# A change to a kernel

A Trainium2 kernel in Tile. Each change is traced through the code before it is run; then its result is given, and at the end why.

## The inputs

From the reference program:

~~~python
D_MODEL = 2048
BATCH = 1
SEQ = 256
DEPTH = 1
GRID_W = 64
CTX_LEN = 256
EPS = 1e-6
A_WIDTH = D_MODEL // 2
A_HEAD = 64
A_HEADS = A_WIDTH // A_HEAD
A_DECAY_RANK = 64
A_ICLR_RANK = 64
A_LN_EPS = 64e-5
B_WIDTH = D_MODEL // 2
B_HEADS = 4
B_KEY = B_WIDTH // 2
B_DK = B_KEY // B_HEADS
B_DV = B_WIDTH // B_HEADS
B_GATE_RANK = 16
B_GATE_NORM = 16.0
B_CHUNK = 64
IN_SIZES = (3 * A_WIDTH, A_WIDTH, 2 * A_DECAY_RANK, 2 * A_ICLR_RANK,
            B_KEY, B_KEY, B_WIDTH, B_WIDTH, 2 * B_GATE_RANK, D_MODEL, D_MODEL)
P_IN = 3 * A_WIDTH + A_WIDTH + 2 * A_DECAY_RANK + 2 * A_ICLR_RANK + 2 * B_KEY + 2 * B_WIDTH + 2 * B_GATE_RANK + 2 * D_MODEL
kernel_name = "hybrid_rwkv7_gla_gated_dit_layer"
_first_inputs = setup_inputs
_narrow_inputs = setup_inputs
~~~

The reference program's inputs, by name, type and shape:

~~~text
x: float32 [1, 256, 2048]
c: float32 [1, 2048]
ctx: float32 [1, 256, 2048]
c_ctx: float32 [2048]
w_mod: float32 [1, 2048, 6144]
b_mod: float32 [1, 6144]
norm_g: float32 [1, 2048]
w_in: float32 [1, 2048, 11552]
conv_w: float32 [1, 3, 3, 3072]
a_w0: float32 [1, 2, 1024]
a_w2: float32 [1, 2, 64, 1024]
a_a0: float32 [1, 2, 1024]
a_a2: float32 [1, 2, 64, 1024]
a_k_k: float32 [1, 1024]
a_k_a: float32 [1, 1024]
a_r_k: float32 [1, 16, 64]
a_lnx_g: float32 [1, 1024]
a_lnx_b: float32 [1, 1024]
b_gk_w2: float32 [1, 2, 16, 512]
b_gk_b: float32 [1, 2, 512]
b_norm_g: float32 [1, 256]
w_a: float32 [1, 1024, 2048]
w_b: float32 [1, 1024, 2048]
w_out: float32 [1, 2048, 2048]
final_g: float32 [2048]
~~~

## The kernel

This version passes the check below. Parts that the changes do not touch are left out, as marked.

~~~python
from contextlib import ExitStack
import concourse.bass as bass
import concourse.tile as tile
from concourse import mybir
from concourse.masks import make_identity
F32 = mybir.dt.float32
F32R = mybir.dt.float32r
BF = mybir.dt.bfloat16
I32 = mybir.dt.int32
AF = mybir.ActivationFunctionType
OP = mybir.AluOpType
AX = mybir.AxisListType
PSUM = bass.MemoryType.PSUM
D = 2048
P = 128
KT = D // P
C_R, C_K, C_V, C_ZA, C_LW, C_LA = 0, 1024, 2048, 3072, 4096, 4224
C_Q, C_KB, C_VB, C_ZB, C_LG, C_GA, C_GB = 4352, 4864, 5376, 6400, 7424, 7456, 9504
KDEC = 0.6065306597126334 * 0.5
PAR = {}
# ... lines 21 to 28 left out
        per = 0
# ... lines 30 to 58 left out
class Claim:
    def __init__(self, group, shape, name, *deps):
        self.group, self.shape, self.name, self.deps = group, shape, name, deps
class Issue:
# ... lines 63 to 67 left out
        self.at, self.rd, self.rings, self.free_at, self.tracks = {}, {}, {}, {}, []
# ... lines 69 to 77 left out
    def box(ap):
        st, n = ap.ap[0]
        p0, c0 = divmod(ap.offset, st) if st else (0, ap.offset)
# ... lines 81 to 150 left out
    def tile(self, pool, shape, dt, name, tag, bufs):
        r = self.rings.setdefault((pool.name, tag), [])
        x = pool.tile(shape, dt, name=name, tag=tag, bufs=bufs)
        if len(r) >= bufs:
            self.free_at[x.tensor.name] = self.rd.get(r[-bufs], 0.0)
        r.append(x.tensor.name)
        return x
    def keep(self, x):
        self.kept[x.tensor.name] = {}
        return x
    def bank(self, group):
# ... lines 162 to 170 left out
    def rel(self, x):
        nm = x.tensor.name
        b = self.bank_of.pop(nm)
        self.busy.discard(b)
        self.bank_free[b] = self.rd.get(nm, 0.0)
    def spawn(self, prio, gen, name=""):
        self.n += 1
        tr = [prio, self.n, gen, None, name, 0.0, None]
        self.tracks.append(tr)
        self.tracks.sort(key=lambda x: (x[0]() if callable(x[0]) else x[0], x[1]))
        self.step(tr, None)
# ... lines 182 to 249 left out
        self.__dict__.update(iss=iss, eng=eng, key=key, lazy=lazy)
# ... lines 251 to 262 left out
        self.iss, self.pool, self.name = iss, pool, pool.name
    def tile(self, shape, dt, name, tag=None, bufs=1):
        if tag is None:
            return self.pool.tile(shape, dt, name=name)
        return self.iss.tile(self.pool, shape, dt, name, tag, bufs)
# ... lines 268 to 272 left out
def hybrid_layer(tc, a, out):
    nc = tc.nc
    es = ExitStack()
    with es:
        es.enter_context(tc.manual_schedule())
        cp = es.enter_context(tc.tile_pool(name="const", bufs=1))
        ps = es.enter_context(tc.tile_pool(name="ps", bufs=1, space=PSUM))
        wp = es.enter_context(tc.tile_pool(name="w", bufs=1))
        dp = es.enter_context(tc.tile_pool(name="spill", bufs=1, space=bass.MemoryType.DRAM))
# ... lines 282 to 289 stand in the diff
        DV, AC, PO, PE, DM = (Eng(iss, e, k, True) for e, k in engs)
        w_in = a["w_in"][0]
        w_mod = a["w_mod"][0]
        CTX, LAT, ALL = slice(0, 256), slice(256, 512), slice(0, 512)
        hes = ExitStack()
        hp = Pool(iss, hes.enter_context(tc.tile_pool(name="h", bufs=1, side="right")))
        hH = hp.tile([P, KT, 512], F32R, name="hH")
        hL = hp.tile([P, KT, 512], F32R, name="hL")
# ... lines 298 to 300 left out
        groups = [names[:4], names[4:], "c0", "c1"]
# ... lines 302 to 308 left out
        sp = Pool(iss, ses.enter_context(tc.tile_pool(name="start", bufs=1)))
# ... lines 310 to 312 left out
        def load_vec(g, col):
            st = sp.tile([P, P], F32, name="vst", tag="vst", bufs=4)
            n, c0 = 0, col
# ... lines 316 to 330 left out
        def load_x(tt):
            xt = sp.tile([P, D], F32, name="xt", tag="xt", bufs=4)
            src = a["ctx"][0] if tt < 2 else a["x"][0]
            Q.dma_start(xt, src[(tt % 2) * P:(tt % 2) * P + P, :])
            xts.append(xt)
# ... lines 336 to 338 left out
        for x in later:
            Q.dma_start(*x)
        later.clear()
        wms = []
        KGROUPS = [(k, 2) for k in range(0, KT, 2)]
        wm_order = [(P * b0, nk * P, r) for k0, nk in KGROUPS for b0 in (k0, 16 + k0) for r in range(2 * nk)]
        def load_wm():
# ... lines 346 to 353 stand in the diff
        for tt in range(2, 4):
            load_x(tt)
        for g in groups[1:]:
            col = load_vec(g, col)
        for _ in range(6):
            load_wm()
        ident = cp.tile([P, P], F32, name="ident")
        make_identity(nc, ident)
        J = sp.tile([P, 64], F32, name="J")
        K = sp.tile([P, 64], F32, name="K")
        m_ab = cp.tile([P, 2, 2, 64], F32, name="m_ab")
        m_r = cp.tile([P, 2, 2, 64], F32, name="m_r")
        m_g = hp.tile([P, 2, 64], F32, name="m_g")
        bo = cp.tile([P, P], F32, name="bo")
        G.memset(bo, 0.0)
# ... lines 369 to 388 left out
        def vec_block(k):
            st, n, c0 = vst[k]
            pt = yield Claim("gg", [P, P], "vpt", st)
# ... lines 392 to 446 left out
        jobs = []
        state = {}
        class Job:
            def __init__(self, src, chunks, accs, mm, done, gate=None, half_gate=None, take=None, skip=False, hold=None):
                self.src, self.chunks, self.accs, self.mm, self.done = src, chunks, accs, mm, done
                self.gate, self.half_gate = gate, half_gate
                self.take, self.skip, self.hold = take, skip, hold
                self.pos, self.tiles, self.left = 0, None, 2 * len(chunks)
        halves = []
        st = {"job": None, "raws": 0}
# ... lines 457 to 476 left out
        iss.dbg = dbg
# ... lines 478 to 543 left out
        def add_cm(src, c0, which, sl, prio, fn, take=None, skip=False, bank="acc"):
# ... lines 545 to 559 left out
        DONE = set()
        xT = sp.tile([P, KT, 512], F32, name="xT")
        def norm_track():
# ... lines 563 to 567 left out
            rs = yield from rsqrt(sp, ss, [P, 4], "rx")
            for q in range(4):
                for tt in range(4):
                    iss.spawn(2, flip_track(q, tt, rs), "flip")
        def flip_track(q, tt, rs):
            x = xts[tt][:, 512 * q:512 * q + 512]
            yield DV.tensor_scalar(x, x, rs[:, tt:tt + 1], None, op0=OP.mult)
            pt = yield Claim("xp", [P, 4, P], "xpt", x)
            yield [PE.transpose(pt[:, k, :], x[:, k * P:k * P + P], ident) for k in range(4)]
            yield (AC.copy if (q + tt) % 4 else DV.tensor_copy)(xT[:, 4 * q:4 * q + 4, tt * P:tt * P + P], pt)
            rel(pt)
            DONE.add(("x", q, tt))
        def mod_track():
            yield lambda: "cs" in DONE
# ... lines 582 to 604 stand in the diff
            pm = yield Claim(group, [P, nk, 2], "pm", gv)
            yield [PE.matmul(pm[:, j, :], gv[:, j * P:j * P + P], w, start=True, stop=True) for j in range(nk)]
            yield DV.tensor_tensor(modv[:, b0:b0 + nk, :], pm, vv("b_mod", b0, nk)[:, :, None].to_broadcast([P, nk, 2]),
                                   op=OP.add)
            rel(pm)
            DONE.add(("mod", b0))
        def apply_track():
            for k0, nk in KGROUPS:
                yield lambda: ("mod", k0) in DONE and ("mod", 16 + k0) in DONE and all(("x", k0 // 4, t) in DONE for t in range(4))
                sc = sp.tile([P, 4, 2], F32, name="sc", tag="sc", bufs=2)[:, 0:nk, :]
                yield DV.scalar_tensor_tensor(sc, modv[:, 16 + k0:16 + k0 + nk, :], 1.0,
                                              vv("norm_g", k0, nk)[:, :, None].to_broadcast([P, nk, 2]),
# ... lines 617 to 674 left out
        def tg_track(acc, j, i):
# ... lines 676 to 679 left out
            rel(acc)
            yield DM.dma_start(tgs[j][i], tg)
            S_tg.n += 1
# ... lines 683 to 689 stand in the diff
                    Q.dma_start(w2p[32 * g + 16 * d:32 * g + 16 * d + 16, d, :], a["b_gk_w2"][0, d][:, P * h:P * h + P])
            ge = gp.tile([P, 2, 512], F32, name="ge", tag="ge", bufs=1)
            gm = gp.tile([P, 2, 512], F32, name="gm", tag="gm", bufs=1)
            for d in range(2):
                pg = yield Claim("gg", [P, 512], "pgk", gl["lg"], w2p)
                yield PE.matmul(pg, w2p[:, d, :], gl["lg"], start=True, stop=True)
                b = vv("b_gk_b", 4 * d + h)
                yield AC.activation(ge[:, d, :], pg, AF.Abs, bias=b)
                yield DV.tensor_scalar(gm[:, d, :], pg, b, 0.0, op0=OP.add, op1=OP.min)
                rel(pg)
# ... lines 700 to 704 left out
        def gla_track(h, gp):
# ... lines 706 to 709 left out
            for d in range(2):
                gi = gm[:, d, :]
# ... lines 712 to 727 left out
                bt = gp.tile([P, 4], F32, name="bt", tag="bt", bufs=2)
# ... lines 729 to 778 left out
            at = gp.tile([P, 2, 64], F32, name="at", tag="at", bufs=1)
            yield DV.tensor_tensor(at, am[:, :, 0, :], am[:, :, 1, :], op=OP.add)
            ons = []
            for tt in range(2):
# ... lines 783 to 793 left out
                on = gp.tile([P, 256], F32, name="on", tag="on", bufs=2)
# ... lines 795 to 800 left out
                ons.append(on)
            DONE.add(("gla1", h))
            for j in range(2):
                yield lambda: ("b", 2 * h + j) in szs
                pT = yield Claim("gg", [P, 2, P], "pT", *ons)
                yield [PE.transpose(pT[:, tt, :], ons[tt][:, j * P:j * P + P], ident) for tt in range(2)]
# ... lines 807 to 809 left out
                rel(pT)
                yield DM.dma_start(yb[:, 2 * h + j, :], sz)
                S_sz.n += 1
# ... lines 813 to 823 stand in the diff
                yield b[i:i + n]
        def ch(ap):
# ... lines 826 to 831 stand in the diff
            wl = fp.tile([P, 2, 2, P], F32, name="wl", tag="wl", bufs=1)
            for i, nm in enumerate(("a_w2", "a_a2")):
                for hf in range(2):
                    Q.dma_start(wl[half(hf), i], a[nm][0][:, :, P * p:P * p + P].rearrange("d r c -> r d c"))
# ... lines 836 to 838 left out
            yield [PO.tensor_tensor(wL[half(d)], wl[half(d), :, d, :], wH[half(d), :, d, :], op=OP.subtract) for d in range(2)]
            def low_rank(o, i, d):
                return [PE.matmul(o, wH[:, i, d, :], low[:, i, d, :], start=True, stop=False),
                        PE.matmul(o, wL[half(d), i, :], low[half(d), i, d, :], start=False, stop=True)]
            kc = fp.tile([P, 512], F32, name="kc", tag="kc", bufs=1)
            Q.dma_start(kc, kv[p][0])
            ar = RW["ar"]
            sq = iss.tile(fp, [P, 512], F32, "sq", "t0", 2)
            yield AC.activation(sq, kc, AF.Square, scale=vv("a_k_k", p))
            pq = yield Claim("g3", [P, 512], "pq", sq)
            yield PE.matmul(pq, bo, sq, start=True, stop=True)
            rs = iss.tile(fp, [P, 512], F32, "rs", "t0", 2)
            yield [AC.activation(rs, pq, AF.Ln, bias=e12), AC.activation(rs, rs, AF.Exp, scale=-0.5)]
            rel(pq)
# ... lines 853 to 859 stand in the diff
                dr = slice(64 * d, 64 * d + 64)
                pw = yield Claim("g3", [P, 512], "pw", wL, wH)
                yield low_rank(pw, 0, d)
# ... lines 863 to 865 left out
                pal = yield Claim("g3", [P, 512], "pal", wL, wH)
                yield low_rank(pal, 1, d)
                yield DV.tensor_scalar(tw, tw, 1.0, None, op0=OP.add)
                C = iss.tile(fp, [P, 512], F32, "C", "C", 1)
                yield chunk_cumsum(C, tw, d == 1)
# ... lines 871 to 880 left out
                yield [AC.activation(inc, ch(C), AF.Exp, scale=-KDEC), AC.activation(C, C, AF.Exp, scale=KDEC)]
                t1 = iss.tile(fp, [P, 512], F32, "t1", "t2", 1)
                yield DV.scalar_tensor_tensor(t1, ta, 1.0, kn, op0=OP.add, op1=OP.mult)
                for g in range(2):
                    e4 = end[:, 4 * g:4 * g + 4]
# ... lines 886 to 911 stand in the diff
        def bv_track(p, xp, rc, rk):
            k0 = rk
            yield DV.scalar_tensor_tensor(rk, rc, vv("a_r_k", p), k0, op0=OP.mult, op1=OP.mult)
            S_rc.n += 1
            yield lambda: (p < 2 or ("post", p - 2) in DONE) and ("vc", p) in DONE
            vc = RW["vc", p]
            pb = yield Claim("g3", [P, 256], "pb", rk)
            yield PE.matmul(pb, bo, rk, start=True, stop=True)
            bv = xp.tile([P, 256], F32, name="bv", tag="bv", bufs=2)
            yield DV.tensor_tensor(bv, pb, vc[:, LAT], op=OP.mult)
            rel(pb)
            RW[p]["bv"] = bv
            DONE.add(("bv", p))
            DONE.add(("fe", p))
        def v_track(p, fp):
            yield lambda: p == 0 or ("vdone", p - 1) in DONE and ("bv", p - 1) in DONE
# ... lines 928 to 997 stand in the diff
                tm = fp.tile([P, 256], F32, name="tm", tag="tm", bufs=PAR.get("tmb", 2))
                tv = tm[hs, 0:n * j].rearrange("p (a b) -> p a b", b=j)
                yield PO.tensor_tensor(tv, M[:, j + 1:32, j:j + 1].to_broadcast([64, n, j]),
                                       M[:, j:j + 1, 0:j].to_broadcast([64, n, j]), op=OP.mult)
# ... lines 1002 to 1004 left out
            pH = yield Claim("g3", [P, 16, 32], "pH", Lin)
            hq = int(PAR.get("hq", 16))
            for u in range(0, 16, hq):
                yield [PE.matmul(pH[q, u + x, :], RW["GMo"][q, u + x, :], RW["Lin"][q, u + x, :], start=True, stop=True,
                                 tile_position=(q.start, q.start)) for x in range(hq) for q in qs]
            yield AC.copy(GMo, pH[hs])
            rel(pH)
            W = RW["Lin"].rearrange("p a b -> p (a b)").rearrange("p (i u) -> p u i", u=32)
            yield DV.transpose(W[hs].rearrange("p u i -> p i u"), M)
            pZ = yield Claim("g3", [P, 16, 32], "pZ", GMo, Lin)
            for u in range(0, 16, hq):
                yield [PE.matmul(pZ[64 * hd:64 * hd + 32, u + x, :], RW["GMo"][qs[hd], u + x, :], W[qs[hd], 16 + u + x, :],
                                 start=True, stop=True, tile_position=(qs[hd].start, 64 * hd)) for x in range(hq) for hd in range(2)]
            yield lambda: p < 2 or ("sc1", p - 2) in DONE
            for hd in range(2):
                for blk in range(2):
                    r = slice(64 * hd + 32 * blk, 64 * hd + 32 * blk + 32)
                    yield (DV.tensor_copy if hd else AC.copy)(Z[r, :, 32 * blk:32 * blk + 32], W[qs[hd], 16 * blk:16 * blk + 16, :])
                yield (DV.tensor_copy if hd else AC.copy)(Z[64 * hd:64 * hd + 32, :, 32:64], pZ[64 * hd:64 * hd + 32])
            rel(pZ)
            s["Z"] = Z
# ... lines 1026 to 1061 stand in the diff
                if i == 4:
                    pY = yield Claim("py", [P, 4, 64], "pY")
# ... lines 1064 to 1078 stand in the diff
                rel(p1)
                pU = [None, None]
                for hd in range(2):
# ... lines 1082 to 1088 stand in the diff
                yield [PE.matmul(pS[half(hd), d, :], BK[:, hd, i, d, :], UV[:, i, d, hd, :], start=True, stop=True)
                       for d, hd in DH]
                if i >= 4:
                    yield [PE.matmul(pY[half(hd), chunk(i, d) - 4, :], GMr[:, hd, i - 4, d, :], UV[:, i, d, hd, :],
                                     start=False, stop=i == 7, skip_group_check=True) for d, hd in DH]
                Sn = xp.tile([P, 2, 64], F32, name="Sn", tag="Sn", bufs=2)
                if i == 0:
                    yield [DV.tensor_scalar(Sn[:, d, :], pS[:, d, :], Dt[:, i, d:d + 1], None, op0=OP.mult) for d in range(2)]
                else:
                    yield [DV.scalar_tensor_tensor(Sn[:, d, :], pS[:, d, :], Dt[:, i, d:d + 1], SD[:, d, :],
                                                   op0=OP.mult, op1=OP.add) for d in range(2)]
                rel(pS)
# ... lines 1101 to 1107 stand in the diff
            yield DV.tensor_reduce(mu, pY, axis=AX.X, op=OP.add)
            yield DV.tensor_scalar(mu, mu, 1.0 / 64, None, op0=OP.mult)
            xc = xp.tile([P, 4, 64], F32, name="xc", tag="xc", bufs=1)
            yield DV.tensor_tensor(xc, pY, mu[:, :, None].to_broadcast([P, 4, 64]), op=OP.subtract)
            rel(pY)
            xq = xp.tile([P, 4, 64], F32, name="xq", tag="yt", bufs=1)
            DONE.add(("sc", p))
            yield AC.activation(xq, xc, AF.Square)
            var = xp.tile([P, 4], F32, name="var", tag="var", bufs=2)
            yield DV.tensor_reduce(var, xq, axis=AX.X, op=OP.add)
            yield DV.tensor_scalar(var, var, 1.0 / 64, 64e-5, op0=OP.mult, op1=OP.add)
            rl = yield from rsqrt(xp, var, [P, 4], "rl")
            yield DV.tensor_tensor(xc, xc, rl[:, :, None].to_broadcast([P, 4, 64]), op=OP.mult)
            yield lambda: ("a", p) in szs and ("fe", p) in DONE
            pt = yield Claim("g3", [P, 4, 64], "pyt", xc)
# ... lines 1123 to 1126 left out
            yield AC.activation(yt, pt.rearrange("p c t -> p (c t)"), AF.Identity, scale=vv("a_lnx_g", p),
                                bias=vv("a_lnx_b", p))
            rel(pt)
            yield DV.tensor_tensor(yt, yt, s["bv"], op=OP.add)
            yield DV.scalar_tensor_tensor(yt, yt, 0.5, sz, op0=OP.mult, op1=OP.mult)
            S_sz.n += 1
            if p < 7:
                yield DM.dma_start(ya[p], yt)
            else:
                yield from y_split(0, 7, 1, yt[:, None, :])
            DONE.add(("post", p))
        def y_split(i, k, n, y):
            H, L = mg["yH", i][:, k:k + n, :], mg["yL", i][:, k:k + n, :]
            yield AC.copy(H, y)
# ... lines 1141 to 1147 stand in the diff
                kk = k0 + k
                for j in range(H.shape[2] // P):
                    cc = slice(P * j, P * j + P)
                    yield three(ts[j0 + j], kk, False, H[:, k, cc], L[:, k, cc], hH[:, kk, :], hL[:, kk, :],
# ... lines 1152 to 1161 stand in the diff
            def g(acc):
                yield fn(acc)
                rel(acc)
# ... lines 1165 to 1170 stand in the diff
            for d in range(2):
                dr = slice(64 * d, 64 * d + 64)
                yield AC.copy(low[dr, i, d, :], t[dr])
                yield DV.tensor_sub(low[64 - 64 * d:128 - 64 * d, i, d, :], t[dr], low[dr, i, d, :])
            DONE.add(("low", i))
        add_cm(w_in, C_LW, "h", ALL, 5, lambda acc: low_track(acc, 0), bank="s2")
        add_cm(w_in, C_LA, "h", ALL, 5, lambda acc: low_track(acc, 1), bank="s2")
        def lg_track(gp):
            wg = gp.tile([P, 2, 512], F32, name="wg", tag="ge", bufs=1)[:, 0, :].rearrange("p (k c) -> p k c", c=32)
            yield DM.dma_start(wg, w_in[:, C_LG:C_LG + 32].rearrange("(k p) c -> p k c", p=P))
            pg = yield Claim("gg", [P, 512], "plg", wg)
            for k in range(0, KT, 4):
                for x in (hH, hL):
                    yield [PE.matmul(pg[32 * g:32 * g + 32, :], wg[:, k + g, :], x[:, k + g, :].bitcast(F32),
# ... lines 1185 to 1227 left out
        def gate_track():
            def load(i):
                n, k = divmod(i, KT)
                gw.append(pools["gla"].tile([P, 512], F32, name="gw", tag="gw", bufs=2))
# ... lines 1232 to 1304 left out
        OUT = [(0, 512), (512, 512), (1024, 512), (1536, 256), (1792, 256)]
        def add_out(n):
            c0, w = OUT[n]
# ... lines 1308 to 1328 left out
        def out_track(n, i, acc):
            mp = mg["p2"]
            c0, w = OUT[n]
# ... lines 1332 to 1353 left out
        lp = Pool(iss, es.enter_context(tc.tile_pool(name="hlat", bufs=1, reuse_waits="tile")))
        low = lp.tile([P, 2, 2, 512], F32R, name="low")
# ... lines 1356 to 1359 left out
        pools["com"] = Pool(iss, es.enter_context(tc.tile_pool(name="com", bufs=1, reuse_waits="tile")))
        S_kv.n = 2
        ges = ExitStack()
        gp = pools["gla"] = Pool(iss, ges.enter_context(tc.tile_pool(name="gla", bufs=1, reuse_waits="tile")))
# ... lines 1364 to 1373 left out
        gl["lg"] = gp.tile([P, 512], F32, name="lg")
        gl["ones"] = one2[:, 0:1].to_broadcast([P, 256])
        iss.spawn(3, lg_track(gp), "lg")
        for h in range(4):
            iss.spawn(3, gk_track(h, gp), f"gk{h}")
            iss.spawn(4, gla_track(h, gp), f"gla{h}")
        iss.run(lambda: all(("kv", p, j) in DONE for p in range(8) for j in range(2))
                and all(("gla", h) in DONE and ("mod", 32 + 4 * h) in DONE for h in range(4)) and "lat" in DONE)
        ges.close()
        hes.close()
        state["b0"] = iss.small
        iss.groups["acc"] = (0, 1)
        xes, fes = ExitStack(), ExitStack()
        xp = Pool(iss, xes.enter_context(tc.tile_pool(name="rwx", bufs=1, reuse_waits="tile")))
        fp = Pool(iss, fes.enter_context(tc.tile_pool(name="rwf", bufs=1, side="right", reuse_waits="tile")))
        ies = ExitStack()
# ... lines 1390 to 1396 stand in the diff
        RW["Z"] = [iss.keep(xp.tile([P, 16, 64], F32, name=f"Z{i}")) for i in range(2)]
# ... lines 1398 to 1407 stand in the diff
            iss.spawn(PAR.get("pgg", 5), gg_track(p, ip, xp), f"gg{p}")
            iss.spawn(3, inv_track(p, ip, xp), f"inv{p}")
            iss.spawn(4, mv_track(p, ip, xp), f"mv{p}")
            iss.spawn(2, sc_track(p, xp), f"sc{p}")
        iss.run(lambda: ("gg", 7) in DONE and ("fe", 7) in DONE)
        fes.close()
        if PAR:
            print("WB", iss.small - state["b0"])
        DONE.add("C")
        p1 = Pool(iss, es.enter_context(tc.tile_pool(name="mrg1", bufs=1, side="right", reuse_waits="tile")))
        mg["tgfree"] = Slots(TG)
        mg["mB"] = p1.tile([P, KT, 256], F32, name="mB")
        mg["yH", 1] = p1.tile([P, 8, 256], F32R, name="yH1")
        mg["yL", 1] = p1.tile([P, 8, 256], F32R, name="yL1")
# ... lines 1422 to 1455 left out
        mg["p0"] = Pool(iss, es.enter_context(tc.tile_pool(name="mrg0", bufs=1, side="right", reuse_waits="tile")))
# ... lines 1457 to 1467 left out
        def tail_prep():
# ... lines 1469 to 1475 left out
            for q in range(4):
# ... lines 1477 to 1479 left out
                pg = yield Claim("g3", [P, 4, P], "pgb")
# ... lines 1481 to 1523 left out
~~~

## The check

Each version is built for the chip and then run in the instruction-level simulator with its race detector on. The run must end, and the outputs must be finite and agree with the reference within bounds. A version can fail by a data race, a semaphore race, a deadlock, NaN or inf, wrong values, a read of memory that it has not written, or a refusal by the build. The simulator fills memory that was never written with NaN and refuses most reads of bytes that still belong to an earlier tile. Tile gives a tile its slot at its first write; tiles of one tag take their slots in the order in which the code first writes them, while other ready work may be reordered; a deadlock over slots is found when the kernel is built.

## Change 1, to the kernel above

~~~diff
--- before.py
+++ after.py
@@ -282,8 +282,8 @@
         global ISS
         iss = ISS = Issue(ps, {"acc": (0, 1, 2, 3), "pa": (4, 5, 6, 7), "gg": (4, 5, 6, 7), "st": (2,), "u1": (3,), "py": (4,),
                          "g3": (5, 6, 7), "o2": (2, 3),
-                         "f4": (0, 1, 2, 3, 4, 5), "s2": (6, 7),
-                         "xp": (0, 1, 2, 3, 4, 5, 7)})
+                         "f4": (0, 1, 2, 3, 4, 5, 6), "s1": (7,), "s2": (6, 7),
+                         "xp": (0, 1, 2, 3, 4, 5, 6, 7)})
         rel = iss.rel
         engs = (nc.vector, "dve"), (nc.scalar, "act"), (nc.gpsimd, "pool"), (nc.tensor, "pe"), (nc.sync, "dma")
         V, S, G, T, Q = (Eng(iss, e, k, False) for e, k in engs)
@@ -346,8 +346,8 @@
             if len(wms) < len(wm_order):
                 c0, w, r = wm_order[len(wms)]
                 wm = sp.tile([P, 1024 // w, w], F32, name="wm", tag="wm", bufs=6)
-                rows = P * 1024 // w
-                Q.dma_start(wm, w_mod[rows * r:rows * r + rows, c0:c0 + w].rearrange("(k p) c -> p k c", p=P))
+                nr = P * 1024 // w
+                Q.dma_start(wm, w_mod[nr * r:nr * r + nr, c0:c0 + w].rearrange("(k p) c -> p k c", p=P))
                 wms.append(wm)
             if later:
                 Q.dma_start(*later.pop(0))
@@ -582,23 +582,23 @@
             n = 0
             for k0, nk in KGROUPS:
                 for b0 in (k0, 16 + k0):
-                    pg = yield Claim("s2", [P, nk * P], "pg", wms[n])
+                    bank = yield Claim("s1", [P, 2, 2 * P], "pg", wms[n])
+                    pg = bank[:, 0]
                     for r in range(2 * nk):
                         wm = wms[n]
                         yield [PE.matmul(pg[32 * k:32 * k + 32, :], cs[:, 4 * r + k, :], wm[:, k, :],
                                          start=r == 0, stop=r == 2 * nk - 1) for k in range(4)]
                         load_wm()
                         n += 1
-                    iss.spawn(0, mod_block(pg, b0, nk), "mod")
-        def mod_block(pg, b0, nk):
+                    iss.spawn(0, mod_block(bank, b0, nk), "mod")
+        def mod_block(bank, b0, nk):
             gv = sp.tile([P, nk * P], F32, name="gv", tag="gv", bufs=1)
-            yield AC.copy(gv, pg)
-            rel(pg)
-            pt = yield Claim("s2", [P, nk, 4, 32], "pm", gv)
+            yield AC.copy(gv, bank[:, 0])
+            pt = bank[:, 1].rearrange("p (j g m) -> p j g m", j=nk, g=4)
             yield [PE.transpose(pt[:, j].rearrange("p g m -> p (g m)"), gv[:, j * P:j * P + P], ident) for j in range(nk)]
             mv = modv[:, b0:b0 + nk, :]
             yield DV.tensor_reduce(mv, pt[:, :, :, 0:2].rearrange("p j g m -> p j m g"), axis=AX.X, op=OP.add)
-            rel(pt)
+            rel(bank)
             yield DV.tensor_tensor(mv, mv, vv("b_mod", b0, nk)[:, :, None].to_broadcast([P, nk, 2]), op=OP.add)
             DONE.add(("mod", b0))
         def mod_cols(group, gv, w, b0, nk):
@@ -683,7 +683,7 @@
             DONE.add(("tg", j, i))
         gl = {}
         def gk_track(h, gp):
-            yield lambda: "lg" in DONE and (h == 0 or ("gla1", h - 1) in DONE)
+            yield lambda: ("low", 1) in DONE and (h == 0 or ("gla1", h - 1) in DONE)
             w2p = gl["w2p"]
             for d in range(2):
                 for g in range(4):
@@ -813,11 +813,6 @@
             DONE.add(("gla", h))
         def chunk(i, d):
             return i if d == 0 else (3 - i if i < 4 else 11 - i)
-        def keys(o, bk, rhs, hd, r, c):
-            if hd == 0:
-                return [PE.matmul(o, bk[r, c].rearrange("p a b -> p (a b)"), rhs, start=True, stop=True)]
-            return [PE.matmul(o[0:64], bk[r, c, 1, :], rhs, start=True, stop=True),
-                    PE.matmul(o[64:128], bk[r, c, 0, :], rhs, start=True, stop=True)]
         def pieces(b, n):
             n = int(n)
             for i in range(0, len(b), n):
@@ -826,6 +821,8 @@
             return ap.rearrange("p (c t) -> p c t", t=64)
         def half(hd):
             return slice(64 * hd, 64 * hd + 64)
+        def rows(p):
+            return half(p % 2), half(1 - p % 2)
         RW = {}
         def fe_track(p, fp, xp):
             yield lambda: p == 0 or ("feat", p - 1) in DONE
@@ -853,7 +850,7 @@
             kn = fp.tile([P, 512], F32, name="kn", tag="kn", bufs=1)
             yield DV.scalar_tensor_tensor(kn, kc, vv("a_k_k", p), rs, op0=OP.mult, op1=OP.mult)
             Dt = xp.tile([P, 8, 2], F32, name="Dt", tag="Dt", bufs=3)
-            yield lambda: p == 0 or ("gg", p - 1) in DONE and ("bv", p - 1) in DONE
+            yield lambda: p == 0 or all((x, p - 1) in DONE for x in ("gg", "bt", "bv"))
             k0 = fp.tile([P, 256], F32, name="k0", tag="k0", bufs=1)
             bks, exps = [], []
             for d in range(2):
@@ -886,26 +883,28 @@
                     yield DV.tensor_copy(Dt[:, 4 * g:4 * g + 4, d], e4 if d == 0 else e4[:, ::-1])
                 bk = iss.tile(fp, [P, 8, 2, 64], F32, "bk", "bk", 2)
                 yield AC.activation(ta, ta, AF.Identity, scale=kah[:, p:p + 1], bias=kai[:, p:p + 1])
-                bo_ = bk[:, :, 0, :] if d == 0 else bk[:, :, 0, ::-1]
+                xb = p % 2
+                bo_ = bk[:, :, xb, :] if d == 0 else bk[:, :, xb, ::-1]
                 yield DV.scalar_tensor_tensor(bo_, ch(t1), -0.5, ch(C), op0=OP.mult, op1=OP.mult)
                 kd = iss.tile(fp, [P, 512], F32, "kd", "t1", 2)
                 yield DV.tensor_tensor(kd, kc, ta, op=OP.mult)
-                yield DV.tensor_tensor(bk[:, :, 1, :], ch(kd), ch(C), op=OP.mult)
+                yield DV.tensor_tensor(bk[:, :, 1 - xb, :], ch(kd), ch(C), op=OP.mult)
                 if d == 0:
                     yield AC.copy(k0, kd[:, LAT])
                 else:
                     yield DV.tensor_tensor(k0, k0, kd[:, LAT], op=OP.add)
                 bks.append(bk)
                 exps.append((inc, exc))
+                iss.spawn(PAR.get("pbt", 5), bt_track(p, d, bk), "bt")
             yield lambda: p == 0 or ("gg", p - 1) in DONE and ("aq", p - 1) in DONE
             kn8 = kn.rearrange("p (h i t) -> p i h t", h=2, t=64)
             for d in range(2):
-                ao = ar[d][:, :, 0:3:2, :] if d == 0 else ar[d][:, ::-1, 0:3:2, ::-1]
+                ao = ar[:, d, :, 0:2, :] if d == 0 else ar[:, d, ::-1, 0:2, ::-1]
                 yield DV.tensor_tensor(ao, kn8, exps[d][1].rearrange("p (h i) t -> p i h t", h=2), op=OP.mult)
             yield lambda: p in rcs
             rc = rcs[p]
             for d in range(2):
-                yield DV.tensor_tensor(ar[d][:, :, 3, :] if d == 0 else ar[d][:, ::-1, 3, :], ch(rc), exps[d][0][:, 4:8, :], op=OP.mult)
+                yield DV.tensor_tensor(ar[:, d, :, 2, :] if d == 0 else ar[:, d, ::-1, 2, :], ch(rc), exps[d][0][:, 4:8, :], op=OP.mult)
             RW.setdefault(p, {}).update(ar=ar, bks=bks, Dt=Dt)
             DONE.add(("feat", p))
             iss.spawn(PAR.get("pbv", 4), bv_track(p, xp, rc, k0), "bv")
@@ -928,70 +927,75 @@
             vc = RW["vc", p] = fp.tile([P, 512], F32, name="vc", tag="vc", bufs=1)
             yield DM.dma_start(vc, kv[p][1])
             DONE.add(("vc", p))
+        def past(p, i):
+            return lambda: p < 2 or ("st", p - 2, i) in DONE
+        def bt_track(p, d, bk):
+            BK = RW["BK"][p % 2]
+            for g in range(2):
+                yield past(p, 4 * g + 3)
+                pt = yield Claim("g3", [P, 4, P], "pbt", bk)
+                yield [PE.transpose(pt[:, n, :], bk[:, 4 * g + n].rearrange("p a b -> p (a b)"), ident) for n in range(4)]
+                o = BK[:, :, 4 * g:4 * g + 4, d, :].rearrange("p h i c -> p i h c")
+                yield AC.copy(o if d == 0 else o[:, ::-1], pt.rearrange("p n (h c) -> p n h c", h=2))
+                rel(pt)
+            DONE.add(("bt", p) if ("bt", p, 1 - d) in DONE else ("bt", p, d))
         def gg_track(p, fp, xp):
             yield lambda: ("feat", p) in DONE
             s = RW[p]
             ar, bks = s["ar"], s["bks"]
             GM, GMr, BK = s["GM"], s["GMr"], s["BK"] = tuple(RW[n][p % 2] for n in ("GM", "GMr", "BK"))
-            def past(i):
-                return lambda: p < 2 or ("st", p - 2, i) in DONE
-            left = [12]
+            left = [6]
             def done():
                 left[0] -= 1
                 if not left[0]:
                     DONE.add(("gg", p))
-            def ev_c(pg, hd, i2):
-                yield DV.tensor_tensor(GM[:, hd, 2 * i2:2 * i2 + 2], pg[:, :, :, 0, :],
-                                       m_ab[:, hd, None].to_broadcast([P, 2, 2, 64]), op=OP.mult)
-                yield AC.copy(BK[:, hd, 2 * i2:2 * i2 + 2], pg[:, :, :, 1, :])
+            def mask(m, n):
+                return m[:, p % 2, None].to_broadcast([P, n, 2, 64])
+            def ev_c(pg, hd):
+                yield DV.tensor_tensor(GM[:, hd, 0:4], pg, mask(m_ab, 4), op=OP.mult)
                 rel(pg)
                 done()
             def ev_l(pg, hd, i):
-                yield DV.tensor_tensor(GM[:, hd, 4 + i], pg[:, :, 1, :], m_ab[:, hd], op=OP.mult)
-                yield DV.tensor_tensor(GMr[:, hd, i], pg[:, :, 2, :], m_r[:, hd], op=OP.mult)
-                yield AC.copy(BK[:, hd, 4 + i], pg[:, :, 0, :])
+                yield DV.tensor_tensor(GM[:, hd, 4 + i:6 + i], pg[:, :, :, 0, :], mask(m_ab, 2), op=OP.mult)
+                yield DV.tensor_tensor(GMr[:, hd, i:i + 2], pg[:, :, :, 1, :], mask(m_r, 2), op=OP.mult)
                 rel(pg)
                 done()
-            for i2 in range(2):
-                yield past(2 * i2 + 1)
+            yield past(p, 3)
+            for hd in range(2):
+                pg = yield Claim("g3", [P, 4, 2, 64], "pgc", *bks, ar)
+                b = []
+                for i in range(4):
+                    for d in range(2):
+                        bk = bks[d][half(hd), chunk(i, d)]
+                        b += [PE.matmul(pg[half(x), i, d, :], bk[:, x, :], ar[half(hd), d, i, 0, :], start=True, stop=True)
+                              for x in range(2)]
+                yield from pieces(b, PAR.get("gq", 99))
+                iss.spawn(3, ev_c(pg, hd), "evc")
+            for i in (0, 2):
+                yield past(p, 5 + i)
                 for hd in range(2):
-                    r = half(hd)
-                    pg = yield Claim("g3", [P, 2, 2, 2, 64], "pgc", *bks, *ar)
-                    b = []
-                    for ii in range(2):
-                        for d in range(2):
-                            c = chunk(2 * i2 + ii, d)
-                            b += keys(pg[:, ii, d], bks[d], ar[d][r, 2 * i2 + ii, 0:2, :], hd, r, c)
-                    yield from pieces(b, PAR.get("gq", 99))
-                    iss.spawn(3, ev_c(pg, hd, i2), "evc")
-            for i in range(4):
-                yield past(4 + i)
-                for hd in range(2):
-                    r = half(hd)
-                    pg = yield Claim("g3", [P, 2, 3, 64], "pgl", *bks, *ar)
-                    b = []
-                    for d in range(2):
-                        c = chunk(4 + i, d)
-                        b += keys(pg[:, d], bks[d], ar[d][r, i, 1:4, :], hd, r, c)
+                    pg = yield Claim("g3", [P, 2, 2, 2, 64], "pgl", *bks, ar)
+                    b = [PE.matmul(pg[:, ii, d], bks[d][half(hd), chunk(4 + i + ii, d)].rearrange("p a b -> p (a b)"),
+                                   ar[half(hd), d, i + ii, 1:3, :], start=True, stop=True) for ii in range(2) for d in range(2)]
                     yield from pieces(b, PAR.get("gq", 99))
                     iss.spawn(3, ev_l(pg, hd, i), "evl")
         def inv_track(p, fp, xp):
             yield lambda: ("gg", p) in DONE and (p < 2 or ("gi", p - 2) in DONE)
             s = RW[p]
             GM, Z = s["GM"], RW["Z"][p % 2]
-            h0 = 64 * (p % 2)
+            h0 = u0 = 64 * (p % 2)
             hs = slice(h0, h0 + 64)
             qs = [slice(h0 + 32 * hd, h0 + 32 * hd + 32) for hd in range(2)]
             Lin, M, GMo = (RW[n][hs] for n in ("Lin", "M", "GMo"))
             for hd in range(2):
                 for blk in range(2):
-                    r = slice(64 * hd + 32 * blk, 64 * hd + 32 * blk + 32)
+                    r = slice(u0 + 32 * blk, u0 + 32 * blk + 32)
                     cc = slice(32 * blk, 32 * blk + 32)
                     yield AC.copy(RW["Lin"][qs[hd]].rearrange("p t u -> p u t")[:, 16 * blk:16 * blk + 16, :],
                                   GM[r, hd, :, :, cc].rearrange("p i d t -> p (i d) t"))
             yield DV.transpose(M.rearrange("p i c -> p (i c)"), Lin.rearrange("p t u -> p (t u)"))
             for hd in range(2):
-                yield AC.copy(RW["GMo"][qs[hd]], GM[64 * hd:64 * hd + 32, hd, :, :, 32:64].rearrange("p i d t -> p (i d) t"))
+                yield AC.copy(RW["GMo"][qs[hd]], GM[u0:u0 + 32, hd, :, :, 32:64].rearrange("p i d t -> p (i d) t"))
             iss.spawn(3, aq_track(p, xp), "aq")
             for j in range(1, 31):
                 n = 31 - j
@@ -1026,36 +1030,36 @@
             DONE.add(("gi", p))
         def aq_track(p, xp):
             s = RW[p]
-            ar, GM = s["ar"], s["GM"]
-            rq = s["rq"] = xp.tile([P, 2, 4, 64], F32, name="rq", tag="rq", bufs=2)
-            for d in range(2):
-                yield DM.dma_start(rq[:, d], ar[d][:, :, 3, :])
-                for hd in range(2):
-                    for g in range(2):
-                        yield DM.dma_start(GM[half(hd), hd, 4 * g:4 * g + 4, d, :], ar[d][half(hd), :, 2 * g, :])
+            ar, GM, rq = s["ar"], s["GM"], RW["rq"]
+            us = rows(p)[0]
+            for hd in range(2):
+                for g in range(2):
+                    for d in range(2):
+                        yield DM.dma_start(GM[us, hd, 4 * g:4 * g + 4, d, :], ar[half(hd), d, :, g, :])
+                yield DM.dma_start(rq[us, :, :, hd, :], ar[half(hd), :, :, 2, :])
             DONE.add(("aq", p))
         def mv_track(p, fp, xp):
             yield lambda: ("vc", p) in DONE
             UV, vc = RW["UV"], RW["vc", p]
+            vs = rows(p)[1]
             for g in range(2):
                 yield lambda: p == 0 or ("st", p - 1, 4 * g + 3) in DONE
                 pV = yield Claim("g3", [P, 2, 2, 64], "pV", vc)
                 yield [PE.transpose(pV[:, x].rearrange("p h v -> p (h v)"), vc[:, 256 * g + P * x:256 * g + P * x + P], ident)
                        for x in range(2)]
-                for hd in range(2):
-                    q = half(1 - hd)
-                    for par in range(2):
-                        i0, i1 = 4 * g + par, 4 * g + 3 - par
-                        yield AC.copy(UV[q, i0:i0 + 3:2, 0, hd, :], pV[half(par), :, hd, :])
-                        yield AC.copy(UV[q, i1 - 2:i1 + 1:2, 1, hd, :], pV[half(par), ::-1, hd, :])
+                for par in range(2):
+                    i0, i1 = 4 * g + par, 4 * g + 3 - par
+                    yield AC.copy(UV[vs, i0:i0 + 3:2, 0], pV[half(par)])
+                    yield AC.copy(UV[vs, i1 - 2:i1 + 1:2, 1], pV[half(par), ::-1])
                 rel(pV)
             DONE.add(("vdone", p))
             DONE.add(("mv", p))
         def sc_track(p, xp):
-            yield lambda: ("gi", p) in DONE and ("aq", p) in DONE and ("mv", p) in DONE and (p == 0 or ("sc", p - 1) in DONE)
+            yield lambda: all((x, p) in DONE for x in ("gi", "aq", "mv", "bt")) and (p == 0 or ("sc", p - 1) in DONE)
             s = RW[p]
-            rq, Dt, GM, GMr, BK, Z = (s[x] for x in ("rq", "Dt", "GM", "GMr", "BK", "Z"))
-            UV = RW["UV"]
+            Dt, GM, GMr, BK, Z = (s[x] for x in ("Dt", "GM", "GMr", "BK", "Z"))
+            UV, rq = RW["UV"], RW["rq"]
+            us, vs = rows(p)
             DH = [(d, hd) for d in range(2) for hd in range(2)]
             pY = Sc = None
             for i in range(8):
@@ -1064,15 +1068,15 @@
                     yield PE.matmul(pY.rearrange("p c v -> p (c v)"), zb[:, 0:P], zb, start=True, stop=False,
                                     skip_group_check=True)
                 p1 = yield Claim("st", [P, 2, 64], "p1", *(UV[:, i, :, hd, :] for hd in range(2)))
-                kr = [slice(0, P) if i else half(1 - hd) for hd in range(2)]
-                b = [PE.matmul(p1[half(hd), d, :], GM[kr[hd], hd, i, d, :], UV[kr[hd], i, d, hd, :], start=True, stop=True)
+                kr = slice(0, P) if i else vs
+                b = [PE.matmul(p1[half(hd), d, :], GM[kr, hd, i, d, :], UV[kr, i, d, hd, :], start=True, stop=True)
                      for d, hd in DH]
                 if i > 0:
                     SD = xp.tile([P, 2, 64], F32, name="SD", tag="SD", bufs=1)
                     b += [AC.activation(SD[:, d, :], Sc[:, d, :], AF.Copy, scale=Dt[:, i, d:d + 1]) for d in range(2)]
                 yield b
                 if i >= 4:
-                    yield [PE.matmul(pY[half(hd), chunk(i, d) - 4, :], rq[half(hd), d, i - 4, :], UV[half(hd), i, d, hd, :],
+                    yield [PE.matmul(pY[half(hd), chunk(i, d) - 4, :], rq[us, d, i - 4, hd, :], UV[us, i, d, hd, :],
                                      start=False, stop=False, skip_group_check=True) for d, hd in DH]
                 R = xp.tile([P, 2, 64], F32, name="R", tag="R", bufs=1)
                 yield AC.copy(R, p1)
@@ -1082,7 +1086,7 @@
                     pU[hd] = yield Claim(("st", "u1")[hd], [P, 2, 64], f"pU{hd}", R)
                 yield [PE.matmul(pU[hd][half(hd), d, :], Z[half(hd), 2 * i + d, :], R[half(hd), d, :], start=True, stop=True)
                        for d, hd in DH]
-                yield [(DV.tensor_copy if hd else AC.copy)(UV[half(hd), i, :, hd, :], pU[hd][half(hd)]) for hd in range(2)]
+                yield [(DV.tensor_copy if hd else AC.copy)(UV[us, i, :, hd, :], pU[hd][half(hd)]) for hd in range(2)]
                 rel(pU[0])
                 rel(pU[1])
                 pS = yield Claim("st", [P, 2, 64], "pSs", *(UV[:, i, :, hd, :] for hd in range(2)))
@@ -1101,7 +1105,7 @@
                 Sc = Sn
                 DONE.add(("st", p, i))
                 if i < 7:
-                    yield [(AC.copy if hd else DV.tensor_copy)(UV[half(hd), i + 1, :, hd, :], Sn[half(hd)]) for hd in range(2)]
+                    yield [(AC.copy if hd else DV.tensor_copy)(UV[us, i + 1, :, hd, :], Sn[half(hd)]) for hd in range(2)]
             DONE.add(("sc1", p))
             yield lambda: p == 0 or ("post", p - 1) in DONE
             mu = xp.tile([P, 4], F32, name="mu", tag="mu", bufs=2)
@@ -1141,7 +1145,7 @@
             yield DV.tensor_sub(L, y, H)
             for j in range(k, k + n):
                 DONE.add(("y", i, j))
-        NFIRST = 6
+        NFIRST = 7
         def first_mm(ts, H, L, k0, nk, c0):
             j0 = (c0 - C_K) // P
             for k in range(nk):
@@ -1152,10 +1156,10 @@
                                 kk == 0, kk == KT - 1)
         def first_done(ts):
             DONE.add("first")
-            for n, j in enumerate((0, 1, 3, 4, 5, 2)):
+            for j in (0, 1, 3, 4, 5, 6, 2):
                 iss.spawn(PAR.get("pkv", 8), kv_track(ts[j], j, 0), f"kv{j}")
-        jobs.append(Job(w_in, [x for q in range(0, KT, 4) for x in
-                               ((q, 2, C_K, 512), (q + 2, 2, C_K, 512), (q, 4, C_K + 512, 256))],
+        jobs.append(Job(w_in, [x for q in range(0, KT, 2) for x in
+                               ((q, 2, C_K, 512), (q, 2, C_K + 512, P * NFIRST - 512))],
                         [Claim("f4", [P, 512], "acc") for _ in range(NFIRST)], first_mm, first_done,
                         gate=lambda: hready[0] > 1, half_gate=lambda k: lambda: hready[0] >= k))
         def evac(fn, key):
@@ -1165,6 +1169,7 @@
                 DONE.add(key)
             return g
         def low_track(acc, i):
+            yield lambda: "lg" in DONE and (i == 0 or ("low", 0) in DONE)
             t = pools["gla"].tile([P, 512], F32, name="lo", tag="ge", bufs=1)
             yield AC.activation(t, acc, AF.Tanh) if i == 0 else AC.copy(t, acc)
             rel(acc)
@@ -1390,7 +1395,8 @@
         ip = Pool(iss, ies.enter_context(tc.tile_pool(name="rwi", bufs=1, reuse_waits="tile")))
         for n, sh in (("Lin", [P, 32, 32]), ("M", [P, 32, 32]), ("GMo", [P, 16, 32])):
             RW[n] = iss.keep(ip.tile(sh, F32, name=n))
-        ar = RW["ar"] = [iss.keep(xp.tile([P, 4, 4, 64], F32, name=f"ar{d}")) for d in range(2)]
+        RW["ar"] = iss.keep(xp.tile([P, 2, 4, 3, 64], F32, name="ar"))
+        RW["rq"] = iss.keep(xp.tile([P, 2, 4, 2, 64], F32, name="rq"))
         for n, sh in (("GM", [P, 2, 8, 2, 64]), ("BK", [P, 2, 8, 2, 64]), ("GMr", [P, 2, 4, 2, 64])):
             RW[n] = [iss.keep(xp.tile(sh, F32, name=f"{n}{i}")) for i in range(2)]
         RW["UV"] = iss.keep(xp.tile([P, 8, 2, 2, 64], F32, name="UV"))
@@ -1398,10 +1404,6 @@
         for z in RW["Z"]:
             for q in (32, 96):
                 G.memset(z[q:q + 32, :, 0:32], 0.0)
-        for d in range(2):
-            for hd in range(2):
-                r = half(hd)
-                G.tensor_copy(ar[d][r, :, 1, :], ident[r, None, 64 * hd:64 * hd + 64].to_broadcast([64, 4, 64]))
         for p in range(8):
             iss.spawn(PAR.get("pfe", 3.5), fe_track(p, fp, xp), f"fe{p}")
             iss.spawn(3, v_track(p, ip), f"v{p}")
~~~

### Trace

1. The hunks, in diff order.
- Groups: "f4" gains bank 6, new "s1" is bank 7, "xp" gains bank 6.
- `load_wm`: `rows` is renamed `nr`.
- `mod_track`/`mod_block`: one "s1" claim `[P, 2, 256]` holds `pg` and `pt`; one `rel(bank)`.
- `gk_track` gate: ("low", 1) replaces "lg".
- `keys` is removed; `rows(p)` is added.
- `fe_track`: gate adds "bt"; `bk` column `xb = p % 2`; spawns `bt_track`; `ar` becomes `[P, 2, 4, 3, 64]`.
- New `past`, `bt_track` (PE transposes of `bk` into `BK`); `gg_track` is rewritten, `left = [6]`.
- `inv_track`: `GM` rows from `u0`.
- `aq_track`: kept tile `RW["rq"]`, DMAs into rows `us`.
- `mv_track`, `sc_track`: `UV` rows `us`/`vs`; gate adds "bt".
- `NFIRST = 7`, new chunk list; `low_track` gains a gate on "lg".
- `ar`, `rq` allocations; the identity copies into `ar` are removed.

2. Bank 7 in the mod path. The claim is 512 fp32, one bank. `pg` is columns 0:256, `pt` 256:512. Each `k` writes its own quadrant with `start=r == 0`. The transposes read `gv`, so they follow `AC.copy(gv, bank[:, 0])`; `pg` has finished accumulating by then, so clearing the bank's bits loses nothing. The next claim needs `rel(bank)`, which `mod_block` reaches without a claim of its own. `flip_track` holds "xp" banks only until its copy. No cycle forms here.

3. First job. For q = 0, 2, ..., 14 the chunks are 512 and 896 - 512 = 384 columns wide, giving `j0` = 0 (j 0..3) and `j0` = 4 (j 4..6): seven accumulators for banks 0..6. `kk` covers 0..15 in both. The job needs `hready`, which depends on mod (bank 7) and on flips; flips can use bank 7 between mod blocks. The lines that add jobs for the remaining kv columns are left out.

4. Tag "ge" with `bufs=1`: `wg`, `lo` twice, `ge`. The new gates give the order lg, low 0, low 1, gk. `low_track` holds an "s2" bank (6 or 7) while gated; `lg_track` claims "gg" (4..7), and banks 4 and 5 come free once the kv tracks evacuate. The place of "lg" in `DONE` is left out.

5. `bk` layout against the masks. Old rows for head `hd`: b keys on `half(hd)`, masked by `m_ab[:, hd]`. New: `pg[half(x)]` takes `bk[:, x, :]`, and b sits at `x = p % 2`, so b rows are `half(p % 2)` = `us`, masked by `m_ab[:, p % 2]`. The latent matmul flattens `(a b)` in the same order. `inv_track` reads b rows at `u0 = 64 * (p % 2)`. These agree.

6. `ar` indices. Old slots 0 and 2 (h = 0, 1) become 0 and 1; old slot 3 becomes 2. Context reads slot 0, latent reads `1:3` as (a, r), and `ev_l` sends index 0 to `GM`, index 1 to `GMr`. Evacuations: 2 + 2 x 2 = 6, equal to `left`. Nothing reads the removed identity slot. `pgc` is 4 x 2 x 64 = 512 columns, `pgl` 2 x 2 x 2 x 64 = 512; every matmul has `start=True, stop=True` and each bank sees one row range `half(hd)`.

7. `bt_track` values. `pt[:, n]` has partitions (x, t) and columns (hd, c). For d = 0 step i = 4g + n uses chunk i. For d = 1, g = 0, `o[:, ::-1]` sends n = 0 to i = 3, and `chunk(3, 1)` = 0; g = 1 sends chunk 4 to i = 7, `chunk(7, 1)` = 4. `past(p, 4 * g + 3)` follows the last read of those `BK` steps by p - 2. ("bt", p) is added by the second finisher. The "bk" ring of 2 is reused only after ("bt", p - 1) and ("gg", p - 1).

8. `UV` rows swap between consecutive p. `mv_track(p)` writes rows `half(1 - p % 2)`, the `us` rows of p - 1, for steps 4g..4g+3, after ("st", p - 1, 4g + 3). The last write by p - 1 there precedes that mark; `UV[us, 4]` written after step 3 lies in g = 1. Step 0 reads only `vs`; `UV[us, 0]` is written from `pU` before `pS` reads all rows. `sc_track(p)` starts after ("sc", p - 1).

9. One step of `sc_track`. `p1` contracts `GM[us]` (a from `aq_track`, channel-major) with the state in `UV[us]`, and `GM[vs]` with V. `pY` takes `rq[us, ...]` and `UV[us, ...]`, both starting on the same partition. Both heads now use the same row tile, so the row-tile bank rule in the Trainium skill, "PSUM — Partial Sum Buffer", is not newly touched. Copies from `half(hd)` to `us` shift partitions by 0 or 64, one input each.

10. `rq` reuse. `aq_track(p)` writes rows `us`, last read by `sc_track(p - 2)` at step 7, where `pY` matmuls precede ("st", p - 2, 7). ("gg", p) needs `past(p, 7)`, and `aq_track` is spawned after it. p - 1 reads the other half. The `GM[us]` DMAs are emitted after the `Lin` and `GMo` copies that read those rows. Dependency tracking orders them; the body of `keep` tracking is left out.

11. Is the `rq` DMA pattern legal? Destination `rq[us, :, :, hd, :]` steps d by 512 and i by 128 elements, which merge to 8 runs of 64; source steps 768 and 192, which merge likewise. Partitions come from dim 0 only, as the Trainium skill, "DMA: Bandwidth & Descriptors", requires, and no element repeats. `mask(m_ab, 4)` is a four-dim operand with a zero step. `o` in `bt_track` has steps 128, 1024, 1, with -128 when reversed, inside the 16-bit step field.

12. Space. Old `ar` 2 x 4096 B plus `rq` 2 x 2048 B = 12288 B; new `ar` 6144 B plus `rq` 4096 B = 10240 B. SBUF use falls in `rwx`.

13. Progress in the scan phase. `bt_track(p)` is gated before it claims, on `sc_track(p - 2)`, which needs ("bt", p - 2), not ("bt", p). `fe_track(p + 1)` needs ("bt", p). The loop ending on ("gg", 7) and ("fe", 7) then closes `fp` (`fes.close()`), which holds `bk`. Could `bt_track(7)` emit after that close? Both are spawned before ("feat", 7); g = 1 is gated on ("st", 5, 7), the same gate as the last `gg` claims. `gg_track` priority defaults to 5, equal to `pbt`; the sort key puts `gg7`, spawned earlier, first. After the gate, gg needs two claims and `evl` at priority 3; the two bt tracks need two claims of three "g3" banks. The exit condition does not name ("bt", 7), so a transpose of `bk` may be emitted after the close, while pool "mrg1" takes the same right side. ("fe", 7) comes from `bv_track`, gated on ("post", 5), which follows ("st", 5, 7) by the whole post sequence of p = 5; the bt tracks are likely to finish within it. The scheduler is left out.

14. Weighing. Indices, masks and row halves agree in steps 5 to 10, and no certain fault appears. The riskiest access is the `bk` transpose of `bt_track(7)` against `fes.close()`; the gate `("post", p - 2) in DONE` in `bv_track` delays that close but does not strictly order it. The seven-bank first job is the second risk. The version is expected to pass.

Verdict before the run: it passes the check (chance of passing: 66 in 100).

### Result

The version passed the check.

## Why change 1 passed

A near version failed with a data race:

~~~text
PsumBankConflict: PSUM bank conflict (core 0): PE WRITE(pgc_6435) and the earlier PE WRITE(pgc_6435) both use PSUM bank 5, partitions 0-31, and nothing orders them: the earlier instruction is PE instruction #3433 and engine PE is only synchronized with PE instructions through #3385. PSUM collision: two Tensor Engine matmuls from different row tiles (stationary operands at SBUF partitions 0 and 64, tiling mode 64x64) write the same PSUM bank quadrant (partitions 0-63 and 0-63) without ordering. The PE array runs different row tiles of one tiling mode concurrently; on trn2 this is NRT error 1004 (PSUM_COLLISION) at 4 or more fp32 columns per matmul and silently wrong sums at 1-2 columns.
[cut]
~~~

From that version to this one (the hunks that bear on the fault; 8 others are left out):

~~~diff
--- before.py
+++ after.py
@@ -950,39 +950,34 @@
                 if not left[0]:
                     DONE.add(("gg", p))
-            def mask(m):
-                return m[:, p % 2, None].to_broadcast([P, 2, 2, 64])
-            def ev_c(pg, i2):
-                for hd in range(2):
-                    yield DV.tensor_tensor(GM[:, hd, 2 * i2:2 * i2 + 2], pg[:, hd], mask(m_ab), op=OP.mult)
+            def mask(m, n):
+                return m[:, p % 2, None].to_broadcast([P, n, 2, 64])
+            def ev_c(pg, hd):
+                yield DV.tensor_tensor(GM[:, hd, 0:4], pg, mask(m_ab, 4), op=OP.mult)
                 rel(pg)
                 done()
-            def ev_l(pg, i):
-                yield DV.tensor_tensor(GM[:, :, 4 + i], pg[:, :, :, 0, :], mask(m_ab), op=OP.mult)
-                yield DV.tensor_tensor(GMr[:, :, i], pg[:, :, :, 1, :], mask(m_r), op=OP.mult)
+            def ev_l(pg, hd, i):
+                yield DV.tensor_tensor(GM[:, hd, 4 + i:6 + i], pg[:, :, :, 0, :], mask(m_ab, 2), op=OP.mult)
+                yield DV.tensor_tensor(GMr[:, hd, i:i + 2], pg[:, :, :, 1, :], mask(m_r, 2), op=OP.mult)
                 rel(pg)
                 done()
-            for i2 in range(2):
-                yield past(p, 2 * i2 + 1)
-                pg = yield Claim("g3", [P, 2, 2, 2, 64], "pgc", *bks, ar)
+            yield past(p, 3)
+            for hd in range(2):
+                pg = yield Claim("g3", [P, 4, 2, 64], "pgc", *bks, ar)
                 b = []
+                for i in range(4):
+                    for d in range(2):
+                        bk = bks[d][half(hd), chunk(i, d)]
+                        b += [PE.matmul(pg[half(x), i, d, :], bk[:, x, :], ar[half(hd), d, i, 0, :], start=True, stop=True)
+                              for x in range(2)]
+                yield from pieces(b, PAR.get("gq", 99))
+                iss.spawn(3, ev_c(pg, hd), "evc")
+            for i in (0, 2):
+                yield past(p, 5 + i)
                 for hd in range(2):
-                    r = half(hd)
-                    for ii in range(2):
-                        for d in range(2):
-                            bk = bks[d][r, chunk(2 * i2 + ii, d)]
-                            b += [PE.matmul(pg[half(x), hd, ii, d, :], bk[:, x, :], ar[r, d, 2 * i2 + ii, 0, :], start=True, stop=True)
-                                  for x in range(2)]
-                yield from pieces(b, PAR.get("gq", 99))
-                iss.spawn(3, ev_c(pg, i2), "evc")
-            for i in range(4):
-                yield past(p, 4 + i)
-                pg = yield Claim("g3", [P, 2, 2, 2, 64], "pgl", *bks, ar)
-                b = []
-                for hd in range(2):
-                    r = half(hd)
-                    b += [PE.matmul(pg[:, hd, d], bks[d][r, chunk(4 + i, d)].rearrange("p a b -> p (a b)"), ar[r, d, i, 1:3, :],
-                                    start=True, stop=True) for d in range(2)]
-                yield from pieces(b, PAR.get("gq", 99))
-                iss.spawn(3, ev_l(pg, i), "evl")
+                    pg = yield Claim("g3", [P, 2, 2, 2, 64], "pgl", *bks, ar)
+                    b = [PE.matmul(pg[:, ii, d], bks[d][half(hd), chunk(4 + i + ii, d)].rearrange("p a b -> p (a b)"),
+                                   ar[half(hd), d, i + ii, 1:3, :], start=True, stop=True) for ii in range(2) for d in range(2)]
+                    yield from pieces(b, PAR.get("gq", 99))
+                    iss.spawn(3, ev_l(pg, hd, i), "evl")
         def inv_track(p, fp, xp):
             yield lambda: ("gg", p) in DONE and (p < 2 or ("gi", p - 2) in DONE)
~~~

The easiest place to break was `gg_track`, where the removed `keys` matmuls are rewritten. The rule comes from the Trainium skill, "PSUM — Partial Sum Buffer": two TensorE writes from different row tiles of one tiling mode into one bank × quadrant collide, and software must keep them apart. The message states the same rule.

The near version made one claim per `i2`, `pg = yield Claim("g3", [P, 2, 2, 2, 64], "pgc", *bks, ar)`, with `for hd in range(2)` inside it. Its matmuls wrote `pg[half(x), hd, ii, d, :]` from `bks[d][r, ...]` with `r = half(hd)`. For x = 0, head 0 and head 1 both wrote partitions 0-63 of one bank from stationary operands at SBUF partitions 0 and 64, which is the pair the message reports for `pgc_6435` in bank 5. Its `pgl` claim mixed heads the same way; the printed part of the message does not name it.

This version puts the claim inside the head loop: `for hd in range(2):` then `pg = yield Claim("g3", [P, 4, 2, 64], "pgc", *bks, ar)`. Every operand of that bank is sliced `half(hd)`, and `x` selects only the output partitions and a free-dimension block of `bk`, not the row tile. `pgl` is likewise claimed per `hd`, as in the kernel before the change. Behaviour on the chip: not run.

The trace in hindsight. Step 6 decided it: "each bank sees one row range `half(hd)`"; it stated the fact without naming the row-tile rule, which step 9 cited for `sc_track` only. Steps 3, 4, 10 and 13 rested on left-out lines: the remaining kv jobs, the place of "lg", `keep` tracking and the scheduler. The pass settles, for the simulated schedule, the seven-bank first job, the "ge" order and step 13's doubt on `bt_track(7)` against `fes.close()`; the printed exit condition still does not name ("bt", 7).

To carry over. When matmuls are regrouped into PSUM claims, list for each bank the SBUF start partition of the operands and the output partitions. Matmuls from different row tiles of one tiling mode must not write the same bank quadrant unordered, so where their outputs share quadrants and nothing else orders them, the claim belongs inside the loop that changes the row tile.
